# A change to a kernel

A Trainium2 kernel in raw Bass. Each change is traced through the code before it is run; then its result is given, and at the end why.

## The inputs

From the reference program:

~~~python
D_MODEL = 1024
BATCH = 1
SEQ = 256
DEPTH = 1
SSM_GROUP = 16
SSM_STATE = 64
SSM_WIDTH = D_MODEL // 2
SSM_GROUPS = SSM_WIDTH // SSM_GROUP
HEAD_DIM = 64
N_HEADS = D_MODEL // HEAD_DIM
N_KV = N_HEADS // 4
HPG = N_HEADS // N_KV
ATTN_WIDTH = N_HEADS * HEAD_DIM
KV_WIDTH = N_KV * HEAD_DIM
CMP_BLOCK = 32
CMP_STRIDE = 16
CMP_HIDDEN = 4 * HEAD_DIM
SLC_BLOCK = 64
SLC_TOPK = 16
WINDOW = 512
Q_CHUNK = 64
FORCED_SCORE = 1e4
IN_WIDTH = ATTN_WIDTH + 6 * KV_WIDTH + 3 * N_HEADS + SSM_WIDTH + 2 * D_MODEL
N_GROUPS = 4
EXP_PER_GROUP = 8
N_EXPERTS = N_GROUPS * EXP_PER_GROUP
TOPK_IN_GROUP = 2
D_EXPERT = D_MODEL // 4
MOE_BLOCK = 128
EPS = 1e-6
NEG = -1e30
GRID_W = 64
CTX_LEN = 256
NA_HEADS = 8
NA_WIN_R = 8
NA_WIN_C = 16
GQA_HEADS = 8
GQA_KV_HEADS = 2
Q_BLOCK = 128
ROPE_THETA = 10000.0
N_EXPERTS_2 = 32
TOP_K = 4
D_FF = D_MODEL
SWIGLU_LIMIT = 7.0
SWIGLU_ALPHA = 1.702
EXPERT_BLOCK = 128
NORM_EPS = 1e-6
NA_WIDTH = NA_HEADS * HEAD_DIM
IN_COLS = sum(IN_SPLITS)
def setup_inputs(seed=0):
    out = dict(first_inputs(seed))
    for name, value in second_inputs(seed + 1).items():
        if name != "x":
            out[name + "_2"] = value
    return out
def setup_inputs(seed=0):
    import zlib
    import numpy as np
    out = dict(_drawn_inputs(seed))
    spreads = {}
    factors = {'ada_b': 2.86,
     'norm1_g': 8.0,
     'ssm_lam_re': 8.0,
     'ssm_lam_im': 3.211,
     'ssm_log_dt': 3.302,
     'ssm_b_re': 4.525,
     'ssm_b_im': 6.224,
     'ssm_c_re': 5.281,
     'ssm_c_im': 4.282,
     'nsa_cmp_pos': 8.0,
     'norm2_g': 2.701,
     'moe_b_group': 8.0,
     'moe_b_expert': 7.041,
     'g_pre_mix_2': 2.766,
     'g_post_ffn_2': 4.008,
     'rpb_2': 4.691,
     'g_qnorm_2': 4.212,
     'g_knorm_2': 6.384,
     'b_router_2': 3.074,
     'b_gu_2': 8.0,
     'b_dn_2': 8.0}
    for name, (base, spread) in spreads.items():
        noise = np.random.default_rng([zlib.crc32(name.encode()), seed]).standard_normal(out[name].shape)
        drawn = base * np.exp(spread * noise) if base else spread * noise
        out[name] = __import__('jax').numpy.asarray(drawn.astype(out[name].dtype))
    for name, factor in factors.items():
        out[name] = (out[name] * factor).astype(out[name].dtype)
    return out
~~~

## The kernel

This version passes the check below. Parts that the changes do not touch are left out, as marked.

~~~python
from contextlib import ExitStack
import numpy as np
import concourse.bass as bass
from concourse import mybir
F32 = mybir.dt.float32
BF16 = mybir.dt.bfloat16
I32 = mybir.dt.int32
ALU = mybir.AluOpType
ACT = mybir.ActivationFunctionType
AX = mybir.AxisListType
P = 128
T = 256
D = 1024
KD = D // P
TT = T // P
# ... lines 16 to 19 left out
E = 32
GROUP = {1: 4, 2: 1}
SLOTS = {1: 32, 2: 64}
# ... lines 23 to 29 left out
def constants():
    p = np.arange(P)
    parts = {}
# ... lines 33 to 38 left out
    parts["cmprow"] = (t >= 31).astype(np.float64)
    parts["before"] = (p[:, None] < p[None, :]).astype(np.float64)
    mirror = np.zeros((P, P))
    mirror[p, (p // 64) * 64 + 63 - p % 64] = 1.0
    parts["mirror"] = mirror
    parts["time"] = np.broadcast_to(np.arange(T)[None, :], (P, T))
    col = 63 - p % 64
    c0 = np.clip(col - 8, 0, 48)
    kc = np.arange(64)
    parts["namask"] = np.where((kc[None, :] >= c0[:, None]) & (kc[None, :] < c0[:, None] + 16), 0.0, NEG)
    nf = 16
    freqs = 10000.0 ** (-np.arange(nf) / nf)
    row, cl = t // 64, t % 64
    angr, angc = row[:, :, None] * freqs, cl[:, :, None] * freqs
    parts["ropecos"] = np.concatenate([np.cos(angr), np.cos(angr), np.cos(angc), np.cos(angc)], -1).reshape(P, -1)
# ... lines 54 to 59 stand in the diff
        at += a.shape[1]
        cols.append(a)
    return np.ascontiguousarray(np.concatenate(cols, 1).astype(np.float32))
CONST_ARRAY = constants()
NCONST = CONST_ARRAY.shape[1]
class Counts:
    def __init__(self, known):
        self.known, self.names, self.values, self.n = known, {}, {}, {}
    def mark(self, sem, key):
        name = self.names[id(sem)]
        assert (name, key) not in self.values, (name, key)
        self.n[name] = self.values[name, key] = self.n.get(name, 0) + 1
        return 1
    def nth(self, sem, key):
        return 1 if self.known is None else self.known[self.names[id(sem)], key]
def program(nc, A, const, out, known):
    counts = Counts(known)
    mark, nth = counts.mark, counts.nth
    with ExitStack() as ctx:
# ... lines 79 to 87 left out
        def cst(name, a=None, b=None):
            at, n = CONST[name]
            return K[:, at + (a or 0):at + (n if b is None else b)]
# ... lines 91 to 93 left out
        hN = sb("hN", [P, TT, D])
# ... lines 95 to 107 left out
        arena = sb("arena", [P, ARENA])
        ps = ctx.enter_context(nc.psum_tensor("ps", [P, 8, 512], F32))
        def carve(at, *shape):
            n = int(np.prod(shape))
            assert at + n <= ARENA, (at, n)
            v = arena[:, at:at + n]
            if len(shape) == 2:
                v = v.rearrange("p (a b) -> p a b", b=shape[1])
            if len(shape) == 3:
                v = v.rearrange("p (a b c) -> p a b c", b=shape[1], c=shape[2])
            return v
# ... lines 119 to 186 left out
        qt2 = L3(TT, 512)
        kbN = L3(4, P)
# ... lines 189 to 196 stand in the diff
        ysF, ysM = M(512), M(512)
        xsM1 = biasB[:, 0:1024].rearrange("p (k s) -> p k s", s=P)
        ysF1, ysM1 = biasB[:, 1024:2048], biasB[:, 2048:3072]
        glu = M(512)
        lin = M(512)
# ... lines 202 to 209 stand in the diff
        sel = M(TT, E + 8)
        t1 = M(E * E)
        t2 = M(E * E)
        gx = M(TT, 8)
        m8 = M(TT, 8)
        rt = M(TT, 16)
        crow = M(4, E)
        tabI = sb("tabI", [1, 2, E], I32)
# ... lines 218 to 234 left out
        for i, (n, c, at) in enumerate(IN1):
# ... lines 236 to 261 left out
        for n, c, at in IN2:
# ... lines 263 to 273 left out
        for i, (key, _, _) in enumerate(chunks):
# ... lines 275 to 292 left out
        biasb_in = sem("expert_biases_in")
        xin = sem("x_in")
        filled = signal("psum_filled")
        emptied = signal("psum_emptied")
        vemptied = signal("psum_emptied_by_vector")
        madeV = signal("made_by_vector")
# ... lines 299 to 319 left out
        def mm(*a, start, stop, **k):
            ins = nc.tensor.matmul(*a, start=start, stop=stop, **k)
            if pending[0] and start and not stop:
                ins.then_inc(freed, pending[0])
                pending[0] = 0
            return ins
# ... lines 326 to 351 left out
        for n, k in enumerate(("ssm_c_re", "ssm_c_im")):
            src = A[k].rearrange("g h p -> (g h) p").rearrange("(t q) p -> q t p", q=P)
            dst = cR[:, n, :].rearrange("p (t s c) -> p t s c", t=4, s=2)
# ... lines 355 to 367 left out
        def _(sp):
            sp.dma_start(K[:, :], const[:, :]).then_inc(xin, 16)
            sp.dma_start(hN[:, :, :], A["x"].rearrange("(a p) d -> p a d", p=P)).then_inc(xin, 16)
# ... lines 371 to 374 left out
            def load_moe1(group, wait):
                for j in range(3 * GROUP[1]):
# ... lines 377 to 379 left out
                    sp.dma_start(slot_ap(i, (KD, 256) if j < 8 else (2, D)), src).then_inc(full[i % RING], 16)
            s1, s2 = S[1, "first"], S[2, "first"]
            def free1(j, groups):
                sp.wait_ge((gates_used, s1["hidden"], s1["down"])[j // 4], groups)
# ... lines 384 to 395 left out
            def load_moe2(e, wait):
                for j in range(12):
# ... lines 398 to 402 left out
                    else:
                        src = A["w_dn_2"][bass.ds(e, 1), (j - 8) * 256:(j - 7) * 256, :].rearrange("e (k p) c -> p (e k) c", p=P)
                        sp.dma_start(slot_ap(i, (2, D)), src).then_inc(full[i % RING], 16)
            def free2(e, j):
                if j == 7:
                    sp.wait_ge(s2["hidden"], e)
# ... lines 409 to 416 left out
            for a in range(TT):
                sp.dma_start(out.rearrange("(a p) d -> p a d", p=P)[:, a, :], hN[:, a, :]).then_inc(out_sem, 16)
            sp.wait_ge(out_sem, 16 * TT)
        @block.gpsimd
        def _(g):
            for dst, src in smalls:
                g.dma_start(dst, src).then_inc(tables_in, 16)
            g.wait_ge(madeA, nth(madeA, "cols"))
            for kv in range(2):
                g.wait_ge(emptied, nth(emptied, ("p1", 6 + kv)))
# ... lines 427 to 434 left out
            g.dma_start(hN[:, :, :], A["ctx_2"].rearrange("(a p) d -> p a d", p=P)).then_inc(ctx_in, 16)
            for tt in range(TT):
                if tt == 1:
                    g.wait_ge(filled, nth(filled, ("S", 2, 3)))
                for h in range(8):
                    for r in range(2):
                        row = 2 * tt + r
# ... lines 442 to 450 stand in the diff
        def _(pe):
            ident = cst("ident")
            ones = cst("ones")
            def free_chunk(ins):
                ins.then_inc(freed, 1)
            def transpose(dst, src):
                return nc.tensor.transpose(dst, src, ident[0:src.shape[0], 0:src.shape[0]])
            pe.wait_ge(xin, 32)
            for tt in range(TT):
                for k in range(KD):
                    last = transpose(ps[:, 1 + tt * 2 + k // 4, (k % 4) * P:(k % 4 + 1) * P], hN[:, tt, k * P:(k + 1) * P])
# ... lines 462 to 473 left out
            def modulation(g, k):
                w = weights(pe, ("mod", g, k))
                if k == 0 and g >= 1:
                    pe.wait_ge(emptied, nth(emptied, ("mod rows", g - 1)))
# ... lines 478 to 485 left out
            def turn_modulation(g):
                pe.wait_ge(emptied, nth(emptied, ("mod rows", g)))
                if g >= 1:
                    pe.wait_ge(vemptied if g == 1 else emptied, nth(vemptied if g == 1 else emptied, ("mod columns", g - 1)))
# ... lines 490 to 507 left out
            def take_bank():
                b = turn[0] % 2
                g = turn[0]
                if g >= 2:
                    pe.wait_ge(emptied, nth(emptied, ("p1", g - 2)))
# ... lines 513 to 531 left out
            def ssm_in(j):
                if j >= 2:
                    pe.wait_ge(vemptied, nth(vemptied, ("bu", j - 2)))
                elif j == 0:
                    pe.wait_ge(emptied, nth(emptied, "cT"))
# ... lines 537 to 589 left out
            pe.wait_ge(emptied, nth(emptied, ("p1", turn[0] - 1)))
# ... lines 591 to 673 left out
            def values(n, i, u):
# ... lines 675 to 677 left out
                if n == 1:
                    g, tt, a = u
                    if a == "cmp" and i >= 3:
                        pe.wait_ge(emptied, nth(emptied, ("O", n, i - 1)))
# ... lines 682 to 690 left out
                    last.then_inc(filled, mark(filled, ("O", n, i)))
                else:
                    a, hp, tt = u
                    if i >= 2:
                        pe.wait_ge(emptied, nth(emptied, ("O", n, i - 2)))
# ... lines 696 to 701 left out
                    last.then_inc(filled, mark(filled, ("O", n, i)))
            gate_at = [0, None]
            def gate_products(n):
                for i in range(gate_at[0], gate_at[0] + n):
                    group, m, k = i // (2 * KD), i // KD % 2, i % KD
                    if i % (2 * KD) == 0:
                        gate_at[1] = weights(pe, (("mga", "mgs")[group % 2], group // 2))
                        if group >= 1:
                            pe.wait_ge(emptied, nth(emptied, ("gate", group - 1)))
# ... lines 711 to 731 left out
            pe.wait_ge(emptied, nth(emptied, ("mod columns", 5)))
# ... lines 733 to 740 left out
            pe.wait_ge(emptied, nth(emptied, ("O", 1, len(units1) - 1)))
# ... lines 742 to 773 left out
            def moe_front(n, wr, nr, rbias):
# ... lines 775 to 785 left out
                last.then_inc(filled, mark(filled, "hN" + key))
                pe.wait_ge(madeV, nth(madeV, "chosen" + key))
                for tt in range(TT):
                    mm(ps[:, 5, 128 + tt * E:128 + (tt + 1) * E], cst("before"), Am[:, tt, :], start=True, stop=tt == 0)
                    if tt == 1:
                        last = mm(ps[:, 5, 128 + E:128 + 2 * E], ones, Am[:, 0, :], start=False, stop=True)
                for tt in range(TT):
                    last = mm(ps[0:1, 5, 256:256 + E], ones[:, 0:1], Am[:, tt, :], start=tt == 0, stop=tt == 1)
# ... lines 794 to 800 stand in the diff
                    for tt in range(TT):
                        last = mm(ps[:, 2 * (k // 4), (k % 4) * P:(k % 4 + 1) * P], hN[:, tt, k * P:(k + 1) * P], onehot[:, tt, :],
                                  start=tt == 0, stop=tt == 1)
                last.then_inc(s["gathered"], 1)
# ... lines 805 to 812 stand in the diff
                    last = transpose(ps[:, bank, at + tt * P:at + (tt + 1) * P], onehot[:, tt, :])
                last.then_inc(s["spreadT"], 1)
            def scatter_group(s, ys, onehotT):
                for k in range(KD):
                    last = mm(ps[:, 4 + k // 2, (k % 2) * T:(k % 2 + 1) * T], ys[:, k * P:(k + 1) * P], onehotT,
                              start=False, stop=False, skip_group_check=True)
                last.then_inc(s["scattered"], 1)
            def scatter(s, ys, onehotT):
                for c in (0, 4, 1, 5, 2, 6, 3, 7):
                    r = 64 * (c // 4)
                    last = mm(ps[:, 4 + c // 2, (c % 2) * T:(c % 2 + 1) * T], ys[r:r + 64, (c % 4) * P:(c % 4 + 1) * P],
                              onehotT[r:r + 64, :], start=False, stop=False, skip_group_check=True)
                last.then_inc(s["scattered"], 1)
            def act_turn(n, s):
                for j in range(4 if n == 2 else 2):
                    last = transpose(ps[:, 3, j * P:(j + 1) * P], act[:, j * P:(j + 1) * P] if n == 2 else act[:, j:256:2])
                last.then_inc(s["turned"], 1)
            def group_tile(it, u, j, shape):
                i = moe1_at + 3 * GROUP[1] * u + j
                pe.wait_ge(full[i % RING], it * 32 + 16 * (i // RING + 1))
                return slot_ap(i, shape)
            def hidden_group(it, u, s, xs, first):
# ... lines 835 to 842 left out
                last.then_inc(s["hidden"], 1)
            def down_group(it, u, s):
                w = [group_tile(it, u, 8 + x, (2, D)) for x in range(4)]
                for half in range(2):
                    for f in range(2):
                        for x in range(4):
                            last = mm(ps[32 * x:32 * x + 32, 3 * half, :], actT[:, f, x * 32:(x + 1) * 32],
                                      w[x][:, f, half * 512:(half + 1) * 512], start=f == 0, stop=f == 1)
                last.then_inc(s["down"], 1)
            def rows2(e, j):
                i = moe2_at + j
                pe.wait_ge(full[i % RING], e * 16 + 16 * (i // RING + 1))
                return slot_ap(i, (2, D))
# ... lines 856 to 862 stand in the diff
                    for n in range(2):
                        for r in range(2):
                            last = mm(ps[64 * r:64 * r + 64, 1 + n, :], xs[:, k, :], w[:, n, r * 512:(r + 1) * 512],
                                      start=False, stop=k == KD - 1)
                    if k == KD - 1:
                        last.then_inc(s["hidden"], 1)
                    elif first:
# ... lines 870 to 876 stand in the diff
                        last = mm(ps[64 * r:64 * r + 64, 3, :], actT[:, f % 4, (f // 4) * 64:(f // 4 + 1) * 64],
                                  w[:, f % 2, r * 512:(r + 1) * 512], start=False, stop=f == 7)
# ... lines 879 to 881 left out
            def moe1():
                s, x = S[1, "first"], S[1, "more"]
                def further(it, u, p, q, b):
                    pe.wait_ge(s["ys"], p + 1)
                    pe.wait_ge(x["gather_onehot"], q + 1)
                    gather_group(x, ohgM)
                    pe.wait_ge(x["xs"], q + 1)
                    hidden_group(it, u, x, xsM1, False)
                    pe.wait_ge(x["spread_onehot"], q + 1)
# ... lines 891 to 896 left out
                    pe.wait_ge(x["ys"], q + 1)
                    scatter_group(x, ysM1, ohtM)
                def first(it, u, p):
                    hidden_group(it, u, s, xsP, True)
                    pe.wait_ge(s["gather_onehot"], p + 2)
                    pe.wait_ge(s["ys"], p + 1)
                    gather_group(s, ohgF)
                    pe.wait_ge(s["spread_onehot"], p + 1)
# ... lines 905 to 910 left out
                    pe.wait_ge(s["xs"], p + 2)
                    down_group(it, u, s)
                def begin(it, u, p):
                    pe.wait_ge(s["xs"], p + 1)
                    pe.wait_ge(s["spread"], p + 1)
                pe.wait_ge(s["gather_onehot"], 1)
                gather_group(s, ohgF)
                run_experts(pe, 1, further, first, begin)
                pe.wait_ge(s["ys"], E // GROUP[1] + 1)
                pe.wait_ge(s["spread"], E // GROUP[1] + 1)
                scatter_group(s, ysF1, ohtF[1])
            def moe2():
                s, x = S[2, "first"], S[2, "more"]
                def further(it, u, e, q, b):
                    pe.wait_ge(s["ys"], e + 1)
                    pe.wait_ge(x["gather_onehot"], q + 1)
                    gather(x, ohgM[:, :, 0:SLOTS[2]])
                    pe.wait_ge(x["xs"], q + 1)
                    hidden2(e, u, x, xsM, False)
                    pe.wait_ge(x["act"], q + 1)
                    act_turn(2, x)
                    pe.wait_ge(x["spread_onehot"], q + 1)
                    spread_turn(x, ohsM, 1, 0)
                    pe.wait_ge(x["actT"], q + 1)
                    down2(e, u, x, False)
                    pe.wait_ge(x["ys"], q + 1)
# ... lines 937 to 958 stand in the diff
                scatter(s, ysF, ohtF[1])
            moe_front(1, wr1, 36, rb[0:1, 0:36])
# ... lines 961 to 966 left out
            for tt in range(TT):
                for k in range(KD):
                    last = transpose(ps[:, 1 + tt * 2 + k // 4, (k % 4) * P:(k % 4 + 1) * P], hN[:, tt, k * P:(k + 1) * P])
# ... lines 970 to 977 left out
            def bank2():
                g = turn2[0]
                if g >= 4:
                    pe.wait_ge(emptied, nth(emptied, ("p2", g - 4)))
# ... lines 982 to 1026 left out
            pe.wait_ge(emptied, nth(emptied, "kbT"))
            pe.wait_ge(emptied, nth(emptied, ("p2", turn2[0] - 1)))
            pe.wait_ge(madeV, nth(madeV, ("bias", 0)))
            attention(2, units2)
            pe.wait_ge(emptied, nth(emptied, ("O", 2, len(units2) - 1)))
# ... lines 1032 to 1051 left out
            for c in range(4):
# ... lines 1053 to 1057 left out
                        last = mm(ps[:, 4 + c, m * T:(m + 1) * T], w[:, k, m * P:(m + 1) * P], mgd[:, k, :],
                                  start=k == 0, stop=k == KD - 1)
                last.then_inc(filled, mark(filled, ("y2", c)))
# ... lines 1061 to 1067 stand in the diff
            sumsq("postf", 0, hT[:, :, T:2 * T])
            pe.wait_ge(madeV, nth(madeV, "xout"))
            for tt in range(TT):
# ... lines 1071 to 1074 left out
        def _(act_):
            a = nc.scalar.activation
            for dst, src in vectors:
                act_.dma_start(dst, src).then_inc(small_in, 16)
            def copy(dst, src, scale=1.0):
                return a(dst, src, ACT.Copy, scale=scale)
            def sqrt(key, dst):
                act_.wait_ge(madeV, nth(madeV, ("var", key)))
                a(dst, dst, ACT.Sqrt).then_inc(madeA, mark(madeA, ("std", key)))
# ... lines 1084 to 1107 left out
            def mod_rows(g):
                act_.wait_ge(filled, nth(filled, ("mod rows", g)))
                copy(mod_row.rearrange("p a b -> p (a b)"), ps[:, 3, :]).then_inc(emptied, mark(emptied, ("mod rows", g)))
            def mod_columns(g):
# ... lines 1112 to 1118 left out
                last.then_inc(emptied, mark(emptied, ("mod columns", g)))
# ... lines 1120 to 1133 left out
            def ssm_matrices():
# ... lines 1135 to 1137 left out
                last.then_inc(emptied, mark(emptied, "bbT"))
# ... lines 1139 to 1141 left out
                last.then_inc(emptied, mark(emptied, "cT"))
            turn = [0]
            nsin = [0]
            def take(fn):
                g = turn[0]
                act_.wait_ge(filled, nth(filled, ("p1", g)))
                fn(ps[:, g % 2, :]).then_inc(emptied, mark(emptied, ("p1", g)))
# ... lines 1149 to 1162 left out
            for i, (n, c, _) in enumerate(IN1):
                if n in ("u", "q"):
                    dst = (uT if n == "u" else qT)[:, 2 * c:2 * c + 2, :]
                    take(lambda b: copy(dst, two(b), 0.125 if n == "q" else 1.0))
                elif n in ("kslc", "kwin"):
                    dst = kslc if n == "kslc" else kwin
# ... lines 1169 to 1238 left out
            def outs(n, i, u):
                if n == 1:
# ... lines 1241 to 1243 left out
                    act_.wait_ge(filled, nth(filled, ("O", n, i)))
                    last = copy(oT[:, 2 * g:2 * g + 2, tt * P:(tt + 1) * P], ps[:, 6, 0:2 * P].rearrange("p (a b) -> p a b", a=2))
                else:
                    x, hp, tt = u
                    act_.wait_ge(filled, nth(filled, ("O", n, i)))
                    last = copy(o2[:, (0 if x == "na" else 4) + hp, tt * P:(tt + 1) * P], ps[:, 6 + i % 2, 0:P])
                last.then_inc(emptied, mark(emptied, ("O", n, i)))
            gate_at = [0]
            def gate_products(n):
                for i in range(gate_at[0], gate_at[0] + n):
                    if i % (2 * KD) == 2 * KD - 1:
# ... lines 1255 to 1257 left out
                        dst = mgd[:, 2 * c:2 * c + 2, :] if x == 0 else hT[:, 2 * c:2 * c + 2, T:2 * T]
                        copy(dst, ps[:, 7, :].rearrange("p (m t) -> p m t", t=T)).then_inc(emptied, mark(emptied, ("gate", group)))
# ... lines 1260 to 1279 left out
            def moe_front(key, do_square=True):
# ... lines 1281 to 1284 left out
                act_.wait_ge(filled, nth(filled, "hN" + key))
                for tt in range(TT):
                    for q in range(2):
                        if key == "f1":
                            last = copy(hN[:, tt, :].rearrange("t (k p) -> t k p", p=P)[:, :, q * 64:(q + 1) * 64],
                                        ps[:, 1 + tt * 2 + q, :].rearrange("t (p k) -> t k p", k=KD))
                        else:
                            last = copy(hN[:, tt, q * 512:(q + 1) * 512], ps[:, 1 + tt * 2 + q, :])
                last.then_inc(madeA, mark(madeA, "hN" + key))
                act_.wait_ge(madeV, nth(madeV, "shifted" + key))
                last = a(Wt[:, :, 0:E], lg[:, :, 0:E], ACT.Exp)
                if key == "f1":
                    last = a(rt[:, :, 0:4], gx[:, :, 0:4], ACT.Exp)
                last.then_inc(madeA, mark(madeA, "exp" + key))
                act_.wait_ge(madeV, nth(madeV, "ready" + key))
            def moe(n):
                s, x = S[n, "first"], S[n, "more"]
                w = 512 if n == 2 else 256
                def block_of(s, q, onehotT):
                    act_.wait_ge(s["glu"], q)
                    a(sg[:, 0:w], glu[:, 0:w], ACT.Sigmoid, scale=1.702 if n == 2 else 1.0).then_inc(s["sig"], 1)
                    act_.wait_ge(s["turned"], q)
                    copy(actT.rearrange("p a b -> p (a b)")[:, 0:w], ps[:, 3, 0:w]).then_inc(s["actT"], 1)
                    act_.wait_ge(s["spreadT"], q)
                    copy(onehotT, ps[:, 3, T:2 * T] if n == 1 else ps[:, 1, 0:T]).then_inc(s["spread"], 1)
                run_experts(act_, n, lambda it, u, e, q, b: block_of(x, q + 1, ohtM),
                            lambda it, u, e: block_of(s, e + 1, ohtF[u % 2]))
            attention(1, units1)
            act_.wait_ge(filled, nth(filled, "z"))
            for m in range(2):
                last = a(sgl[:, m, :, :].rearrange("p a b -> p (a b)"), ps[:, m, :], ACT.Sigmoid)
            last.then_inc(madeA, mark(madeA, "ysig"))
# ... lines 1317 to 1335 left out
            def take2(fn):
                g = turn2[0]
                act_.wait_ge(filled, nth(filled, ("p2", g)))
                fn(ps[:, g % 4, :]).then_inc(emptied, mark(emptied, ("p2", g)))
# ... lines 1340 to 1362 left out
            copy(kbT[0:64, 1, :], ps[0:64, 7, :]).then_inc(emptied, mark(emptied, "kbT"))
# ... lines 1364 to 1386 left out
        def _(v):
            V = nc.vector
            tt_, ts, stt = V.tensor_tensor, V.tensor_scalar, V.scalar_tensor_tensor
# ... lines 1390 to 1393 left out
            def rms(key, bank, dst, n=D):
                v.wait_ge(filled, nth(filled, ("ss", key)))
                ts(dst, ps[:, bank, 0:T], 1.0 / n, EPS, ALU.mult, ALU.add).then_inc(madeV, mark(madeV, ("var", key)))
# ... lines 1397 to 1409 left out
            V.tensor_copy(ident16, cst("ident"))
# ... lines 1411 to 1413 left out
            V.tensor_copy(packs[32:48, 2, :].rearrange("p (s c) -> p s c", s=2),
                                     dt2[32:48, :, None].broadcast_to([16, 2, 64])).then_inc(madeV, mark(madeV, "dt rows"))
# ... lines 1416 to 1424 left out
            def step(ins):
                v.drain()
# ... lines 1427 to 1431 left out
            tt_(sm(3), sm(2), sm(3), ALU.subtract).then_inc(madeV, mark(madeV, "angle"))
# ... lines 1433 to 1478 left out
            def fraction(j):
# ... lines 1480 to 1484 left out
                stt(f, cst("time"), th, f, ALU.mult, ALU.subtract).then_inc(madeV, mark(madeV, ("fr", j)))
# ... lines 1486 to 1523 left out
            def maxima(n, i, u):
# ... lines 1525 to 1528 left out
                dst = stat[:, i % 2, 0:ns].rearrange("p (a s) -> p a s", a=2)
                V.tensor_reduce(dst, sc[:, :, :, 0:m], AX.X, ALU.max, negate=True).then_inc(madeV, mark(madeV, ("mx", n, i)))
# ... lines 1531 to 1546 left out
            def bias(tt):
                v.wait_ge(bias_in[tt], 256)
                x = nab2[:, :, :].rearrange("p h (r c) -> p (h r) c", c=64)
                tt_(x, x, over(cst("namask"), 32), ALU.add).then_inc(madeV, mark(madeV, ("bias", tt)))
# ... lines 1551 to 1561 left out
            v.wait_ge(emptied, nth(emptied, ("p1", 12)))
# ... lines 1563 to 1594 left out
            def top(scores, n, kth, chosen, a1, a2):
# ... lines 1596 to 1605 left out
                step(ts(chosen, chosen, kth - 0.5, None, ALU.is_lt))
            def top_experts(scores, kth, chosen, tt):
                best, gt, eq, cum = m8[:, tt, :], t1[:, 0:E], t1[:, E:2 * E], t1[:, 2 * E:3 * E]
# ... lines 1609 to 1611 left out
                ts(gt, scores, t_, None, ALU.is_gt)
                step(ts(eq, scores, t_, None, ALU.is_equal))
                V.tensor_reduce(left, gt, AX.X, ALU.add)
                step(V.tensor_tensor_scan(cum, cst("ones", 0, E), eq, 0.0, ALU.mult, ALU.add))
                step(ts(left, left, -1.0, kth + 0.5, ALU.mult, ALU.add))
                step(stt(eq, cum, left, eq, ALU.is_lt, ALU.mult))
                step(tt_(chosen, gt, eq, ALU.add))
# ... lines 1619 to 1631 stand in the diff
                step(last)
                if key == "f1":
                    step(V.tensor_copy(gx[:, :, 0:4], lg[:, :, 0:4]))
# ... lines 1635 to 1637 left out
                    for tt in range(TT):
                        e4 = t1[:, 0:E].rearrange("p (g e) -> p g e", e=8)
                        step(ts(gx[:, tt, 4:8], gx[:, tt, 4:8], -1.0, -NEG, ALU.add, ALU.mult))
                        step(tt_(e4, lg[:, tt, 4:36].rearrange("p (g e) -> p g e", e=8), B(gx[:, tt, 4:8], 8), ALU.add))
                        step(V.tensor_copy(lg[:, tt, 0:E], t1[:, 0:E]))
                        step(ts(gx[:, tt, 0:4], gx[:, tt, 0:4], rt[:, tt, 8:9], None, ALU.subtract))
                for tt in range(TT):
                    top_experts(lg[:, tt, 0:E], 2 if key == "f1" else 4, Am[:, tt, :], tt)
# ... lines 1646 to 1670 left out
                step(V.tensor_reduce(rt[:, :, 10], Wt[:, :, 0:E], AX.X, ALU.add))
# ... lines 1672 to 1675 left out
                for tt in range(TT):
                    last = ts(Wt[:, tt, 0:E], Wt[:, tt, 0:E], rt[:, tt, 10:11], None, ALU.mult)
# ... lines 1678 to 1680 left out
            def moe(n):
                s, x = S[n, "first"], S[n, "more"]
                w = 512 if n == 2 else 256
                def of_slots(slots):
# ... lines 1685 to 1696 stand in the diff
                        d4 = dst.rearrange("p a (x s) -> p a x s", s=SLOTS[1])
                        step(tt_(d4, of_slots(slots), of_group(sel, g), ALU.is_equal))
                        last = tt_(d4, d4, of_group(Wt, g), ALU.mult)
                    else:
                        for tt in range(TT):
                            for x in range(2):
                                e = bass.ds(g, 1)
                                last = ts(dst[:, tt, x * SLOTS[2]:(x + 1) * SLOTS[2]], slots, sel[:, tt, e], Wt[:, tt, e],
# ... lines 1705 to 1711 stand in the diff
                    last.then_inc(s["xs"], 1)
                def ys_out(s, dst, dst1):
                    if n == 1:
                        V.tensor_copy(dst1[:, 0:512], ps[:, 0, :])
                        V.tensor_copy(dst1[:, 512:1024], ps[:, 3, :]).then_inc(s["ys"], 1)
# ... lines 1717 to 1723 stand in the diff
                        V.tensor_copy(glu[:, 0:w], ps[:, 1, 0:w]).then_inc(s["glu"], 1)
                        v.drain()
                        tt_(lin[:, 0:w], ps[:, 1, w:2 * w], glu[:, 0:w], ALU.mult)
                    else:
                        ts(glu, ps[:, 1, :], 7.0, None, ALU.min).then_inc(s["glu"], 1)
                        ts(lin, ps[:, 2, :], 7.0, -7.0, ALU.min, ALU.max)
# ... lines 1730 to 1734 left out
                slots0 = cst("time", 0, SLOTS[n])
                def further(it, u, e, q, b):
                    slots = cst("time")[:, bass.ds(b * SLOTS[n], SLOTS[n])]
                    gather_onehot(x, ohgM, e, slots)
                    spread_onehot(x, ohsM, e, slots)
                    v.wait_ge(x["gathered"], q + 1)
                    pair_out(x, xsM1) if n == 1 else xs_out(x, xsM)
                    units(x, q + 1)
                    v.wait_ge(x["down"], q + 1)
# ... lines 1744 to 1767 stand in the diff
            v.wait_ge(filled, nth(filled, "moe1"))
            for k in range(KD):
# ... lines 1770 to 1783 left out
            v.wait_ge(emptied, nth(emptied, ("p2", 3)))
# ... lines 1785 to 1789 left out
            ts(rn[:, 0:24], rn[:, 0:24], 1.0 / HD, EPS, ALU.mult, ALU.add).then_inc(madeV, mark(madeV, ("var", "heads")))
# ... lines 1791 to 1797 left out
            for x, x1, x2, nh in ((qbN, qt1, qt2, 8), (kbN, kt1, qt2, 2)):
                for tt in range(TT):
                    h3 = lambda y: y[:, tt, 0:nh * HD].rearrange("p (h d) -> p h d", d=HD)
                    h5 = lambda y: y[:, tt, 0:nh * HD].rearrange("p (h a b c) -> p h a b c", a=2, b=2, c=16)
                    tt_(h3(x1), h3(x), over(cst("ropecos", tt * HD, (tt + 1) * HD), nh), ALU.mult)
                    sn = cst("ropesin", tt * HD, (tt + 1) * HD).rearrange("p (a b c) -> p a b c", a=2, b=2)
                    for b in range(2):
                        tt_(h5(x2)[:, :, :, b, :], h5(x)[:, :, :, 1 - b, :],
                            sn[:, None, :, b, :].broadcast_to([P, nh, 2, 16]), ALU.mult)
                    v.drain()
                    step(tt_(h3(x), h3(x1), h3(x2), ALU.add))
            V.tensor_copy(kt1[:, :, 0:HD], kbN[:, :, HD:2 * HD])
# ... lines 1810 to 1815 stand in the diff
                for k in range(KD):
                    last = stt(xT[:, k, :], o2[:, k, :], g_[:, k:k + 1], xT[:, k, :], ALU.mult, ALU.add)
                last.then_inc(madeV, mark(madeV, out_key))
            residual("post", gain[:, 4, :], "xf2")
            moe_front("f2", gain[:, 5, :], mod2[:, 24:32, 0], 32)
# ... lines 1821 to 1823 left out
_SQUEEZE = ["ada_w", "ada_b", "norm1_g", "w_in", "ssm_lam_re", "ssm_lam_im", "ssm_log_dt", "ssm_b_re", "ssm_b_im",
# ... lines 1825 to 1828 left out
            "w_o_2", "w_router_2", "b_router_2", "w_gu_2", "b_gu_2", "w_dn_2", "b_dn_2"]
# ... lines 1830 to 1845 left out
        A = {name: nc.dram_tensor(f"in_{name}_dram", shape, F32, kind="ExternalInput").ap()
             for name, shape in shapes.items()}
# ... lines 1848 to 1852 left out
~~~

## The check

Each version is built for the chip and then run in the instruction-level simulator with its race detector on. The run must end, and the outputs must be finite and agree with the reference within bounds. A version can fail by a data race, a semaphore race, a deadlock, NaN or inf, wrong values, a read of memory that it has not written, or a refusal by the build. The simulator fills memory that was never written with NaN and refuses most reads of bytes that still belong to an earlier tile.

## Change 1, to the kernel above

~~~diff
--- before.py
+++ after.py
@@ -54,6 +54,7 @@
     parts["ropesin"] = np.concatenate([-np.sin(angr), np.sin(angr), -np.sin(angc), np.sin(angc)], -1).reshape(P, -1)
     parts["parity"] = ((p[:, None] // 16) % 2 == (p[None, :] // 64)).astype(np.float64)
     parts["half"] = (p[:, None] // 64 == np.arange(2)[None, :]).astype(np.float64)
+    parts["third"] = (p[:, None] % 32 == np.arange(E + 1)[None, :]).astype(np.float64)
     at, cols = 0, []
     for name, a in parts.items():
         CONST[name] = (at, a.shape[1])
@@ -189,8 +190,9 @@
         kt1 = L3(4, P)
         M = Lay()
         biasB = M(3072)
+        bias16 = biasB[:, 0:1536].bitcast(BF16)
+        bias32 = carve(4608, 3072)
         xsP, xsM = M(KD, P), M(KD, SLOTS[2])
-        xsF = xsP.rearrange("p a b -> p (a b)")[:, 0:KD * SLOTS[2]].rearrange("p (k s) -> p k s", s=SLOTS[2])
         ohgF, ohgM = M(TT, P), M(TT, P)
         ohsF, ohsM = M(TT, P), M(TT, P)
         ohtF, ohtM = [M(T), M(T)], M(T)
@@ -202,8 +204,8 @@
         sg = M(512)
         act = M(512)
         actT = M(4, P)
-        esel = [M(SLOTS[2]), M(SLOTS[2])]
-        zero = M(512)
+        esel16 = [M(SLOTS[2] // 2).bitcast(BF16), M(SLOTS[2] // 2).bitcast(BF16)]
+        zero16 = M(256).bitcast(BF16)
         lg = M(TT, 36)
         Am = M(TT, E)
         Wt = M(TT, E + 4)
@@ -442,9 +444,10 @@
                         src = bass.AP(tensor=A["rpb_2"].tensor, offset=h * 465 + (7 - row) * 31 + 15 - 63,
                                       ap=[[1, 64], [31, 4], [1, 64]])
                         g.dma_start(nab2[64 * r:64 * r + 64, h, :].rearrange("p (a b) -> p a b", b=64), src).then_inc(bias_in[tt], 16)
-            g.wait_ge(madeV, nth(madeV, "biasB"))
-            g.dma_start(biasB[0:E, 0:2048], A["b_gu_2"]).then_inc(biasb_in, 16)
-            g.dma_start(biasB[0:E, 2048:3072], A["b_dn_2"]).then_inc(biasb_in, 16)
+            g.wait_ge(emptied, nth(emptied, ("O", 2, 15)))
+            for r in range(0, 96, 32):
+                g.dma_start(bias32[r:r + E, 0:2048], A["b_gu_2"]).then_inc(biasb_in, 16)
+                g.dma_start(bias32[r:r + E, 2048:3072], A["b_dn_2"]).then_inc(biasb_in, 16)
         units1 = [(g, tt, a) for g in range(4) for tt in range(TT) for a in ("cmp", "slc", "win")]
         units2 = [(a, hp, tt) for tt in range(TT) for a in ("na", "gqa") for hp in range(4)]
         @block.tensor
@@ -794,7 +797,7 @@
                 last.then_inc(filled, mark(filled, "places" + key))
                 pe.wait_ge(madeV, nth(madeV, "tables" + key))
                 for b in range(4):
-                    last = mm(ps[:, 4 + b, :], zero[:, 0:P], zero, start=True, stop=True)
+                    last = mm(ps[:, 4 + b, :], zero16[:, 0:P], zero16, start=True, stop=True)
                 last.then_inc(filled, mark(filled, "zeroed" + key))
             def gather_group(s, onehot):
                 for k in range(KD):
@@ -805,8 +808,14 @@
             def gather(s, xs_onehot):
                 for k in range(KD):
                     for tt in range(TT):
-                        last = mm(ps[:, 0, k * SLOTS[2]:(k + 1) * SLOTS[2]], hN[:, tt, k * P:(k + 1) * P], xs_onehot[:, tt, :],
+                        last = mm(ps[:, 3, k * SLOTS[2]:(k + 1) * SLOTS[2]], hN[:, tt, k * P:(k + 1) * P], xs_onehot[:, tt, :],
                                   start=tt == 0, stop=tt == 1)
+                last.then_inc(s["gathered"], 1)
+            def gather_half(s, onehot, half):
+                for k in range(4):
+                    for tt in range(TT):
+                        d = (4 * half + k) * P
+                        last = mm(ps[:, 0, k * P:(k + 1) * P], hN[:, tt, d:d + P], onehot[:, tt, :], start=tt == 0, stop=tt == 1)
                 last.then_inc(s["gathered"], 1)
             def spread_turn(s, onehot, bank, at):
                 for tt in range(TT):
@@ -856,7 +865,7 @@
             def hidden2(e, u, s, xs, first):
                 for n in range(2):
                     for r in range(2):
-                        mm(ps[64 * r:64 * r + 64, 1 + n, :], esel[u], biasB[:, n * D + r * 512:n * D + (r + 1) * 512],
+                        mm(ps[64 * r:64 * r + 64, 1 + n, :], esel16[u][0:96], bias16[0:96, n * D + r * 512:n * D + (r + 1) * 512],
                            start=True, stop=False)
                 for k in range(KD):
                     w = rows2(e, k)
@@ -870,7 +879,7 @@
                         last.then_inc(used2, 1)
             def down2(e, u, s, first):
                 for r in range(2):
-                    mm(ps[64 * r:64 * r + 64, 3, :], esel[u], biasB[:, 2048 + r * 512:2048 + (r + 1) * 512], start=True, stop=False)
+                    mm(ps[64 * r:64 * r + 64, 3, :], esel16[u][0:96], bias16[0:96, 2048 + r * 512:2048 + (r + 1) * 512], start=True, stop=False)
                 for f in range(8):
                     w = rows2(e, 8 + f // 2)
                     for r in range(2):
@@ -937,22 +946,29 @@
                     pe.wait_ge(x["spread"], q + 1)
                     scatter(x, ysM, ohtM)
                 def first(it, u, e):
-                    hidden2(e, u, s, xsF, True)
-                    pe.wait_ge(s["gather_onehot"], e + 2)
-                    gather(s, ohgF[:, :, 0:SLOTS[2]])
-                    pe.wait_ge(s["act"], e + 1)
-                    pe.wait_ge(s["ys"], e + 1)
-                    act_turn(2, s)
+                    hidden2(e, u, s, xsP[:, :, u * SLOTS[2]:(u + 1) * SLOTS[2]], True)
+                    if u == 0:
+                        pe.wait_ge(s["gather_onehot"], it + 2)
+                        gather_half(s, ohgF, 0)
                     pe.wait_ge(s["spread_onehot"], e + 1)
                     spread_turn(s, ohsF, 1, 0)
+                    pe.wait_ge(s["ys"], e + 1)
                     scatter(s, ysF, ohtF[(u + 1) % 2])
+                    pe.wait_ge(s["act"], e + 1)
+                    act_turn(2, s)
+                    if u == 1:
+                        pe.wait_ge(s["xs"], it * 2 + 3)
+                        gather_half(s, ohgF, 1)
                     pe.wait_ge(s["actT"], e + 1)
                     down2(e, u, s, True)
                 def begin(it, u, e):
-                    pe.wait_ge(s["xs"], e + 1)
+                    pe.wait_ge(s["xs"], it * 2 + 2)
                     pe.wait_ge(s["spread"], e + 1)
                 pe.wait_ge(s["gather_onehot"], 1)
-                gather(s, ohgF[:, :, 0:SLOTS[2]])
+                for half in range(2):
+                    if half == 1:
+                        pe.wait_ge(s["xs"], 1)
+                    gather_half(s, ohgF, half)
                 run_experts(pe, 2, further, first, begin)
                 pe.wait_ge(s["ys"], E + 1)
                 pe.wait_ge(s["spread"], E + 1)
@@ -1061,7 +1077,7 @@
                 freeing()
             sumsq("post", 0, hT[:, :, T:2 * T])
             moe_front(2, wr2, 32, rb[0:1, 36:68])
-            pe.wait_ge(biasb_in, 32)
+            pe.wait_ge(madeV, nth(madeV, "bias16"))
             moe2()
             last = mm(ps[:, 0, 0:1], ones, csil[:, 0:1], start=True, stop=True)
             last.then_inc(filled, mark(filled, "moe2"))
@@ -1619,13 +1635,11 @@
             def moe_front(key, gs, sh, nr):
                 rms(key, 0, rstd[:, 0:T])
                 modulate(hT[:, :, 0:T], xT[:, :, :], rstd[:, 0:T], gs, sh, "h" + key)
-                V.memset(zero, 0.0)
+                V.memset(zero16, 0.0)
                 V.memset(sel[:, :, E:E + 8], 0.0)
                 V.memset(Wt[:, :, E:E + 4], 0.0)
                 V.memset(ohtF[1], 0.0)
                 V.memset(ysF1 if key == "f1" else ysF, 0.0)
-                if key == "f2":
-                    V.memset(biasB, 0.0).then_inc(madeV, mark(madeV, "biasB"))
                 v.wait_ge(filled, nth(filled, "logits" + key))
                 for tt in range(TT):
                     last = V.tensor_copy(lg[:, tt, 0:nr], ps[:, 5, tt * 64:tt * 64 + nr])
@@ -1685,12 +1699,13 @@
                     return slots[:, None, None, :].broadcast_to([P, TT, 4, SLOTS[1]])
                 def of_group(table, g):
                     return table[:, :, bass.ds(g * 4, 4)][:, :, :, None].broadcast_to([P, TT, 4, SLOTS[1]])
-                def gather_onehot(s, dst, g, slots):
+                def gather_onehot(s, dst, g, slots, pair=1):
                     if n == 1:
                         last = tt_(dst.rearrange("p a (x s) -> p a x s", s=SLOTS[1]), of_slots(slots), of_group(sel, g), ALU.is_equal)
                     else:
-                        for tt in range(TT):
-                            last = ts(dst[:, tt, 0:SLOTS[2]], slots, sel[:, tt, bass.ds(g, 1)], None, ALU.is_equal)
+                        for x in range(pair):
+                            for tt in range(TT):
+                                last = ts(dst[:, tt, x * SLOTS[2]:(x + 1) * SLOTS[2]], slots, sel[:, tt, bass.ds(g + x, 1)], None, ALU.is_equal)
                     last.then_inc(s["gather_onehot"], 1)
                 def spread_onehot(s, dst, g, slots):
                     if n == 1:
@@ -1705,7 +1720,9 @@
                                           ALU.is_equal, ALU.mult)
                     last.then_inc(s["spread_onehot"], 1)
                 def xs_out(s, dst):
-                    V.tensor_copy(dst.rearrange("p a b -> p (a b)"), ps[:, 0, :]).then_inc(s["xs"], 1)
+                    V.tensor_copy(dst.rearrange("p a b -> p (a b)"), ps[:, 3, :]).then_inc(s["xs"], 1)
+                def half_out(s, half):
+                    V.tensor_copy(xsP[:, 4 * half:4 * half + 4, :].rearrange("p a b -> p (a b)"), ps[:, 0, :]).then_inc(s["xs"], 1)
                 def pair_out(s, dst):
                     for x in range(2):
                         last = V.tensor_copy(dst[:, 4 * x:4 * x + 4, :].rearrange("p a b -> p (a b)"), ps[:, 2 * x, :])
@@ -1717,7 +1734,7 @@
                     else:
                         V.tensor_copy(dst, ps[:, 3, :]).then_inc(s["ys"], 1)
                 def select(dst, e):
-                    V.tensor_copy(dst, cst("ident")[:, bass.ds(e, 1)].broadcast_to([P, SLOTS[2]]))
+                    V.tensor_copy(dst[0:96], cst("third")[0:96, bass.ds(e, 1)].broadcast_to([96, SLOTS[2]]))
                 def units(s, q):
                     v.wait_ge(s["hidden"], q)
                     if n == 1:
@@ -1744,24 +1761,38 @@
                     ys_out(x, ysM, ysM1)
                 def first(it, u, e):
                     units(s, e + 1)
-                    if n == 2:
-                        select(esel[(u + 1) % 2], e + 1)
-                    v.wait_ge(s["gathered"], e + 2)
-                    pair_out(s, xsP) if n == 1 else xs_out(s, xsF)
-                    gather_onehot(s, ohgF, e + 2, slots0)
+                    if n == 1:
+                        v.wait_ge(s["gathered"], e + 2)
+                        pair_out(s, xsP)
+                        gather_onehot(s, ohgF, e + 2, slots0)
+                    else:
+                        select(esel16[(u + 1) % 2], e + 1)
+                        if u == 1:
+                            v.wait_ge(s["gathered"], it * 2 + 3)
+                            half_out(s, 0)
                     v.wait_ge(s["spreadT"], e + 1)
                     spread_onehot(s, ohsF, e + 1, slots0)
+                    if n == 2 and u == 1:
+                        v.wait_ge(s["gathered"], it * 2 + 4)
+                        half_out(s, 1)
+                        gather_onehot(s, ohgF, it * 2 + 4, slots0, 2)
                     v.wait_ge(s["down"], e + 1)
                     ys_out(s, ysF, ysF1)
                 V.memset(rt[:, :, 13:14], 0.0).then_inc(s["ys"], 1)
                 V.memset(crow[:, 3, 0:1], 0.0).then_inc(s["spread"], 1)
                 if n == 2:
-                    select(esel[0], 0)
-                gather_onehot(s, ohgF, 0, slots0)
+                    select(esel16[0], 0)
+                gather_onehot(s, ohgF, 0, slots0, 1 if n == 1 else 2)
                 spread_onehot(s, ohsF, 0, slots0)
                 v.wait_ge(s["gathered"], 1)
-                pair_out(s, xsP) if n == 1 else xs_out(s, xsF)
-                gather_onehot(s, ohgF, 1, slots0)
+                if n == 1:
+                    pair_out(s, xsP)
+                    gather_onehot(s, ohgF, 1, slots0)
+                else:
+                    half_out(s, 0)
+                    v.wait_ge(s["gathered"], 2)
+                    half_out(s, 1)
+                    gather_onehot(s, ohgF, 2, slots0, 2)
                 run_experts(v, n, further, first)
             moe_front("f1", gain[:, 1, :], mod1[:, 24:32], 36)
             moe(1)
@@ -1810,6 +1841,13 @@
             V.tensor_copy(kt1[:, :, HD:2 * HD], kbN[:, :, 0:HD]).then_inc(madeV, mark(madeV, "rope"))
             attention(2, units2)
             merge("branch2", "gates2", "mgd2")
+            v.wait_ge(biasb_in, 96)
+            step(V.tensor_copy(bias16[0:96], bias32[0:96]))
+            for r in (32, 64):
+                step(tt_(bias32[r:96], bias32[r:96], bias16[r:96], ALU.subtract))
+                last = V.tensor_copy(bias16[r:96], bias32[r:96])
+                step(last)
+            last.then_inc(madeV, mark(madeV, "bias16"))
             def residual(key, g_, out_key):
                 rms(key, 0, rstd[:, 0:T])
                 step(tt_(o2[:, :, :], o2[:, :, :], over(rstd[:, 0:T], KD), ALU.mult))
~~~

### Trace

1. The diff, hunk by hunk.
- `constants()` gains "third", [128, 33].
- `bias16` aliases arena 0:1536 as 3072 bf16 columns. `bias32` is arena 4608:7680. `xsF` goes.
- `esel16` and `zero16` become bf16.
- Pool: six bias DMAs into `bias32` after ("O",2,15), each +16 on `biasb_in`.
- PE: the zeroing matmuls use `zero16`. `gather` moves to bank 3, and a new `gather_half` uses bank 0.
- PE: the bias matmuls use K=96 in bf16.
- PE `moe2.first`, `begin` and the prologue are reordered and recounted.
- PE waits for "bias16" instead of `biasb_in`.
- Vector: `moe_front` loses the `biasB` memset. `gather_onehot` gets `pair`, `xs_out` reads bank 3, `half_out` is new, and `select` uses "third".
- Vector: `first` and the prologue are recounted. After `merge` it splits the bias three ways.

2. "third": is column e+1 in range at the last expert? `select(..., e + 1)` at e=31 asks for column 32 of E+1=33, which exists and is all zero. The extra columns cost 132 bytes per partition. Rows 0, 32 and 64 plus e are 1, so a matmul over 96 rows sums three bias parts.

3. The bias split. Vector writes bf16(b) to rows 0:96. For r=32, rows 32:96 hold b-hi and are rounded again. For r=64, rows 64:96 lose the middle part and are rounded again. The rows are hi, mid and lo, and their sum is close to fp32. Each dependent pair goes through `step`, whose `v.drain()` separates them. Both SBUF inputs of each subtract start at partition r, so the quadrants match. The 64-partition operands start at partition 32. The Trainium skill does not state a partition-count limit for that start, so nothing shown refuses them.

4. Bias DMAs: three trips of two give 6*16 = 96, and Vector waits `biasb_in` 96, the full sum. Pool waits for the last O unit (16 units, index 15), which needs attention work on PE, ACT and Vector and the `bias_in` DMAs that Pool issued ahead of this wait. No cycle appears. Does anything still live in arena 4608:7680 or 0:1536 during `merge` and the residual? The `L3` layout and the `merge` lines are left out, so this remains unsettled. Later users of 4608:7680, such as `V.memset(ohtF[1], 0.0)`, follow the split on Vector after its drains.

5. bf16 operands. `M(SLOTS[2] // 2)` is 32 words, or 64 bf16. `M(256)` is 512 bf16. `esel16[u][0:96]` is [96,64] against [96,512], with fp32 output in one bank. `select` writes exactly 0:96, so no unwritten row is read. `zero16` is memset before "tables". These are sound.

6. `gathered` and `xs` counts.
- PE prologue: half 0 gives gathered 1, then a wait on xs 1, and half 1 gives 2. Vector: half_out(0) gives xs 1, half_out(1) gives xs 2, then the one-hot for experts 2,3 gives gather_onehot 2.
- it=0, u=0: PE waits gather_onehot 2; gathered becomes 3. u=1: Vector waits 3, xs 3; PE waits xs 3, gathered 4; Vector waits 4, xs 4, gather_onehot 3 for experts 4,5.
- it=7: begin asks xs 16, and the prologue plus seven iterations give 2+14=16. u=0 waits gather_onehot 9, and 2+7=9.
- it=15, if the loop covers 32 experts in pairs: waits 32 and 17, both met. The last one-hot starts at expert 34, so it reads `sel` columns 34 and 35, inside E+8=40.

No count is short.

7. Does `half_out(s, 0)` overwrite `xsP` while PE still reads it? It runs at u=1 after `units(s, e + 1)`, whose `v.wait_ge(s["hidden"], q)` covers the second expert's hidden matmuls. The first expert's came earlier on the in-order PE. Bank 0 is reused for half 1 only after xs 2it+3. That closes it.

8. `gather` in bank 3 for further blocks: PE has waited `s["ys"]` e+1, or `x["ys"]` after an earlier further block, so the previous down result is read out. `act_turn(2, x)` follows `x["act"]`, which comes after `xs_out`. This is ordered.

9. Now `first` on PE with bank 1. Before the change the order was hidden2, gather, wait act e+1, wait ys, act_turn, wait spread_onehot, spread_turn. The new order is hidden2; at u=0 a wait and gather_half; `pe.wait_ge(s["spread_onehot"], e + 1)`; `spread_turn(s, ohsF, 1, 0)`; and only after the scatter `pe.wait_ge(s["act"], e + 1)`.

`spread_turn` transposes into `ps[:, 1, 0:256]`. `hidden2` has just put its first half in `ps[:, 1, :]`, and Vector's `ts(glu, ps[:, 1, :], 7.0, None, ALU.min)` reads that bank after `hidden` e+1. Does any earlier wait stand in for act?

10. Run e=0. `spread_onehot` is already 1 from Vector's prologue, before `units`. `gather_onehot` 2 is also from that prologue. The `ys` wait comes after the transposes and needs only 1, from the rt memset. So PE issues hidden2 and the bank-0 gather, then writes bank 1, with no dependence on Vector reading `hidden` 1.

At e=1 there is no gather between: spread_onehot 2 comes from Vector's first(0), before units(1), so the transposes can follow the hidden matmuls directly. A middle trip, e=15, waits spread_onehot 16, which Vector's first(14) supplied. None of these implies that `glu` was read. `s["glu"]` is awaited by ACT in the printed lines, and no PE wait on it appears in this path.

11. Consequence: Vector's read of bank 1 and PE's write to the same bank, all quadrants, are unordered. The Trainium skill's PSUM page says such a pair of engines in one bank and quadrant collides and must be semaphore-guarded. The bytes 0:256 overlap too, so hidden values for the r=0/1 rows could be replaced by transposed one-hots. The `further` path still waits `x["act"]` before its `spread_turn`, so only `first` is exposed.

12. Other moved lines. `scatter` before act needs `ys` e+1, which is waited, and `spread` e+1 from begin. `act_turn` on bank 3 comes after both ys and act. Next unit's hidden2 in bank 1 waits `spread` through begin, assuming `run_experts` calls it per expert; that body is left out. Deadlock: Vector's wait on gathered 2it+4 needs PE past act e+1, which Vector has already posted in units. There is no cycle.

13. Weighing. The counts, bias split and selectors hold. The arena overlap during `merge` is unseen. The certain fault is the missing order between Vector's bank-1 read and PE's `spread_turn`, present from expert 0. Wrong values could follow, but the race detector should meet the unordered pair first. The forecast is a data race on PSUM bank 1.

Verdict before the run: it fails with a data race (chance of passing: 5 in 100).

### Result

The version was refused by the build.

~~~text
AssertionError: TensorTensor input 0 (arena) accesses 64 partitions starting at partition 32; an SBUF/PSUM operand of a non-DMA instruction must start at partition 0 (up to 128 partitions), 64 (up to 64) or 32 or 96 (up to 32)
  line 1888, in kernel: known = program(nc, A, const, out, known)
  line 1402, in program: @block.vector
  line 1847, in _: step(tt_(bias32[r:96], bias32[r:96], bias16[r:96], ALU.subtract))
~~~

## Trying a fix

The message's 64 partitions starting at partition 32 are `bias32[r:96]` at r=32 in the added bias split: 96 - 32 = 64, where a start at 32 allows 32. Input 0 is named; input 1, the output and the following `V.tensor_copy` have the same extent. Step 3 of the trace saw this shape but let it stand. A repair must keep hi, mid and lo one in each of rows 0:32, 32:64 and 64:96. Blocks of 32 rows at 32, 64 and 64 do so: rows 64:96 are subtracted and rounded twice, rows 32:64 once. The start at 64 was already legal. Steps 9 to 11 also found a separate fault: `spread_turn` in `moe2.first` writes bank 1 without waiting for Vector's reads of the hidden result. Moving the existing `act` wait before it restores that order.

~~~diff
--- before.py
+++ after.py
@@ -951,9 +951,9 @@
                         pe.wait_ge(s["gather_onehot"], it + 2)
                         gather_half(s, ohgF, 0)
+                    pe.wait_ge(s["act"], e + 1)
                     pe.wait_ge(s["spread_onehot"], e + 1)
                     spread_turn(s, ohsF, 1, 0)
                     pe.wait_ge(s["ys"], e + 1)
                     scatter(s, ysF, ohtF[(u + 1) % 2])
-                    pe.wait_ge(s["act"], e + 1)
                     act_turn(2, s)
                     if u == 1:
@@ -1844,7 +1844,7 @@
             v.wait_ge(biasb_in, 96)
             step(V.tensor_copy(bias16[0:96], bias32[0:96]))
-            for r in (32, 64):
-                step(tt_(bias32[r:96], bias32[r:96], bias16[r:96], ALU.subtract))
-                last = V.tensor_copy(bias16[r:96], bias32[r:96])
+            for r in (32, 64, 64):
+                step(tt_(bias32[r:r + E], bias32[r:r + E], bias16[r:r + E], ALU.subtract))
+                last = V.tensor_copy(bias16[r:r + E], bias32[r:r + E])
                 step(last)
             last.then_inc(madeV, mark(madeV, "bias16"))
~~~

Every split operand now starts at 32 or 64 and covers 32 partitions, and the three rounds leave the intended hi, mid and lo parts. The moved wait adds no count: Vector's `units` needs only `hidden` and ACT's sigmoid, both available before `spread_turn`, so no cycle appears. The remaining risk is arena use during `merge`, where the left-out layout may still hold live data, and another ordering fault that the refusal hid. A pass is more likely than not. Chance of passing: 77 in 100.

The patched version failed with a data race.

~~~text
RaceCondition: Single-core race (core 0)
READ(arena) without proper synchronization with prior op WRITE(arena) which is DVE instruction #901, but this READ is only synchronized with DVE instructions through #900.
Prior Instruction I-6965 : DVE TensorCopy out=[dt.bfloat16@arena_set+20032:[[32200, 96], [1, 64]]] in=[dt.float32@consts_set:R[DVE_tmp_6970][[1411, 96], [0, 64]]] 
Current Instruction I-4244 :  PE Matmult out=[dt.float32@ps_set+512:[[4096, 64], [1, 512]]] in=[dt.bfloat16@arena_set:[[32200, 96], [1, 512]], dt.bfloat16@arena_set+20032:[[32200, 96], [1, 64]]] start_tensor_calc=True stop_tensor_calc=False tile_size=(128, 64) tile_position=(0, 0) 
~~~

### A second try, on top of the first

The build now accepts the split, so the first fault is gone and another that it hid shows. The prior operation is a Vector copy of a dynamic constant column into bf16 offset 20032. By the `M` allocations that is float 10016, `esel16[1]`. The current operation is the first bias matmul of `hidden2`, into bank 1, reading it. PE is synchronized through Vector instruction 900; the write is 901. `select` for an odd expert runs in Vector's `first` for the even expert. The old `begin` waited `xs` e + 1, posted after that copy. The change waits `xs` it * 2 + 2, met before an odd expert's selector is written. Vector posts `spread_onehot` e + 1 after selector e, so moving that existing PE wait before `hidden2` supplies the missing order. For e >= 1 a `further` block already waits `ys` e + 1, also posted after the copy.

~~~diff
--- before.py
+++ after.py
@@ -947,4 +947,5 @@
                     scatter(x, ysM, ohtM)
                 def first(it, u, e):
+                    pe.wait_ge(s["spread_onehot"], e + 1)
                     hidden2(e, u, s, xsP[:, :, u * SLOTS[2]:(u + 1) * SLOTS[2]], True)
                     if u == 0:
@@ -952,5 +953,4 @@
                         gather_half(s, ohgF, 0)
                     pe.wait_ge(s["act"], e + 1)
-                    pe.wait_ge(s["spread_onehot"], e + 1)
                     spread_turn(s, ohsF, 1, 0)
                     pe.wait_ge(s["ys"], e + 1)
~~~

The prologue posts `spread_onehot` 1 after `select(esel16[0], 0)`, and Vector's `first` for expert e posts e + 2 after the next selector. Each bias matmul is then ordered after its selector. Vector reaches that post once PE has sent `spreadT` e + 1, and at u=1 both gathers, all before the next wait, so no cycle or short count appears. The same wait still covers `ohsF`. Left-out lines and accuracy remain the risk. Chance of passing: 84 in 100.

The patched version passed the check.

The last run confirms build and simulation with all edits together; no run tested the `act` move alone, and nothing was run on a chip. The patch cures the refusal and the selector race. It gives up doing `spread_turn` and `scatter` before the `act` wait. `begin` is another place for the `spread_onehot` wait if it is called per expert.

The first forecast's "Every split operand now starts at 32 or 64" is false for `bias16[0:96]`; its account of `units` guesses at left-out lines. The second's "both gathers" is false: that post precedes Vector's wait on `it * 2 + 4`.

## Why change 1 failed

The build's message supplies the first rule: a compute operand's start partition limits its span, to 128 from 0, 64 from 64, and 32 from 32 or 96. Before the change there was no split, and the bias and selector operands started at partition 0.

The second fault has its own rule: a wait orders a read only if the awaited increment is posted after the write. A wait on a count reached earlier proves nothing about a later write by the same engine. When `xs` went from one post per expert to two per pair, it stopped standing for the odd expert's selector.

On a chip. The build refuses this version, so no program exists and nothing reaches a chip.

The trace in hindsight. Step 3 went wrong. It worked out "The 64-partition operands start at partition 32", then closed with "nothing shown refuses them". A rule not found was taken as permission. The same-quadrant test it did apply compares two inputs with each other and does not bound the span of one operand.

Step 5 checked the size and rows of `esel16` and called the operands sound, but not when `select` runs against `hidden2`. Step 6 recounted `xs` and found no count short, which holds; it did not ask what else the old `xs` wait had ordered. The race in the second run lies there.

Step 13 repeats both slips in "The counts, bias split and selectors hold", and ranked the bank-1 fault first, although a refusal precedes any simulation. The missing order of steps 9 to 11 follows from the printed lines, but no run showed it: the first try moved the `act` wait before the simulator ran. The patched version keeps that move.

To carry over. When a change slices a compute operand by partition, write down start and count for every loop trip and test them against the builder's limits: 128 from 0, 64 from 64, 32 from 32 or 96. Two inputs in the same quadrant do not settle that test. When a change recounts a wait, list every earlier read and write that the old wait covered and find what now orders each one.
